# A change to a kernel

A Trainium2 kernel in raw Bass. Each change is traced through the code before it is run; then its result is given, and at the end why.

## The inputs

From the reference program:

~~~python
D_MODEL = 1024
BATCH = 1
SEQ = 1024
DEPTH = 2
DEC_BATCH = 1
DEC_SEQ = 32
PAST_LEN = 512
CHUNK = 64
N_EVEN = (DEPTH + 1) // 2
N_ODD = DEPTH // 2
SSM_WIDTH = D_MODEL // 2
SSM_GROUP = 16
SSM_GROUPS = SSM_WIDTH // SSM_GROUP
SSM_STATE = 64
DT_MIN = 1e-3
DT_MAX = 1e-1
HEAD_DIM = 64
N_HEADS = (D_MODEL // 2) // HEAD_DIM
N_KV_HEADS = 2
GQ = N_HEADS // N_KV_HEADS
WINDOW = 128
WINDOW_CHUNKS = WINDOW // CHUNK
ROPE_THETA = 10000.0
EVEN_IN = SSM_WIDTH + (N_HEADS + 2 * N_KV_HEADS) * HEAD_DIM
CONV_WIDTH = 3
N_MEM = 256
X_HEADS = 4
X_HEAD_DIM = D_MODEL // X_HEADS
D_FF = 2816
EPS = 1e-6
NEG = -1e30
kernel_name = 'hybrid_s5_swa_shortconv_stream_step'
F32 = jnp.float32
~~~

The reference program's inputs, by name, type and shape:

~~~text
x_prompt: float32 [1, 1024, 1024]
x_sample: float32 [1, 32, 1024]
mem_prompt: float32 [1, 256, 1024]
cache_win_k: float32 [1, 1, 128, 2, 64]
cache_win_v: float32 [1, 1, 128, 2, 64]
state_ssm_re: float32 [1, 1, 32, 64]
state_ssm_im: float32 [1, 1, 32, 64]
state_conv_mix: float32 [1, 1, 2, 1024]
state_conv_ffn: float32 [2, 1, 2, 2816]
cache_mem_k: float32 [2, 1, 256, 4, 256]
cache_mem_v: float32 [2, 1, 256, 4, 256]
norm_mix: float32 [2, 1024]
norm_xattn: float32 [2, 1024]
norm_ffn: float32 [2, 1024]
norm_final: float32 [1024]
w_in_even: float32 [1, 1024, 1280]
w_out_even: float32 [1, 1024, 1024]
ssm_a_re: float32 [1, 32, 64]
ssm_a_im: float32 [1, 32, 64]
ssm_log_dt: float32 [1, 32, 64]
ssm_b_re: float32 [1, 32, 64, 16]
ssm_b_im: float32 [1, 32, 64, 16]
ssm_c_re: float32 [1, 32, 16, 64]
ssm_c_im: float32 [1, 32, 16, 64]
ssm_d: float32 [1, 32, 16]
w_glu: float32 [1, 512, 512]
attn_sinks: float32 [1, 8]
w_in_odd: float32 [1, 1024, 3072]
conv_mix_w: float32 [1, 3, 1024]
w_out_odd: float32 [1, 1024, 1024]
xattn_wq: float32 [2, 1024, 1024]
xattn_wkv: float32 [2, 1024, 2048]
xattn_wo: float32 [2, 1024, 1024]
ffn_w_up: float32 [2, 1024, 5632]
ffn_conv_w: float32 [2, 3, 2816]
ffn_w_down: float32 [2, 2816, 1024]
~~~

## The kernel

This version passes the check below. Parts that the changes do not touch are left out, as marked.

~~~python
from contextlib import ExitStack
import numpy as np
import concourse.bass as bass
from concourse import mybir
F32, F32R, I32 = mybir.dt.float32, mybir.dt.float32r, mybir.dt.int32
ALU = mybir.AluOpType
ACT = mybir.ActivationFunctionType
AX = mybir.AxisListType
P = 128
D, KT = 1024, 8
SEQ, DEC = 1024, 32
NCH, CW = 3, 354
TW = NCH * CW
S0 = TW - DEC
# ... lines 15 to 17 left out
CK, NCK = 8, SEQ // 8
CC = NCK + 1 + DEC // CK
# ... lines 20 to 27 stand in the diff
N0, T0 = {}, {}
_n = _t = 0
for _name, _b, _tl in PHASES:
    N0[_name], T0[_name] = _n, _t
# ... lines 32 to 36 left out
for _name, _w in [("g_mix0", 8), ("g_x0", 8), ("g_f0", 8), ("g_mix1", 8), ("g_x1", 8), ("g_f1", 8), ("g_fin", 8),
                  ("cm_w", 24), ("cm_s", 16), ("cf_w0", 66), ("cf_s0", 44), ("cf_w1", 66), ("cf_s1", 44),
                  ("sink", 8), ("a_re", 16), ("a_im", 16), ("log_dt", 16), ("h0_re", 16), ("h0_im", 16)]:
# ... lines 40 to 46 stand in the diff
        self.sem, self.n = sem, len(names)
        self.k = {x: i + 1 for i, x in enumerate(names)}
    def at(self, name, i=0):
        return self.sem, i * self.n + self.k[name]
GAIN = {"inp": "g_mix0", "x0": "g_x0", "f0": "g_f0", "c1": "g_mix1", "x1": "g_x1", "f1": "g_f1", "fin": "g_fin"}
QSLOT = {"k": 0, "q0": 1, "q1": 0, "q2": 1, "q3": 0}
# ... lines 53 to 59 left out
def build(nc, a):
    with ExitStack() as ctx:
        cursor = [16512]
        def place(name, shape, dt=F32, offset=None):
            size = (4 * int(np.prod(shape[1:])) + 31) // 32 * 32
            if offset is None:
                offset = cursor[0]
                cursor[0] += size
            return nc.alloc_sbuf_tensor_at(name, shape, dt, offset=(offset + 31) // 32 * 32)
        def region(start, limit):
            start = (start + 31) // 32 * 32
            pos = [start]
            def put(name, shape, dt=F32):
                t = place(name, shape, dt, offset=pos[0])
                pos[0] += (4 * int(np.prod(shape[1:])) + 31) // 32 * 32
                assert pos[0] <= limit, (name, pos[0] - limit)
                return t
            return put
# ... lines 78 to 88 left out
        hh_off = cursor[0]
        HH = place("HH", [P, 2, TW], F32R)
        HL = place("HL", [P, 2, TW], F32R)
        hh_end = cursor[0]
        rstd_off = cursor[0]
        RSTD = place("RSTD", [P, TW])
# ... lines 95 to 101 left out
        arena, end = cursor[0], 229344
        put = region(arena, end)
# ... lines 104 to 107 left out
        WX = place("WX", [P, 2, BLK], offset=arena)
        WHX = put("WHX", [P, 2, BLK], F32R)
        WLX = [put("WLX0", [P, BLK], F32R), place("WLX1", [P, BLK], F32R, offset=rstd_off + 4 * TW)]
        XR = place("XR", [P, KT, TW], offset=x_end - 4 * KT * TW)
        put = region(16512, xh_off)
        PR, PI = put("PR", [P, 16, 8, 16]), put("PI", [P, 16, 8, 16])
# ... lines 114 to 131 stand in the diff
        put = region(16512, xh_off)
        MR2 = put("MR2", [P, KT, NMEM])
        WK = [put(f"WK{x}", [P, BLK]) for x in range(6)]
        put = region(arena, end)
        UJ = put("UJ", [P, 4, CK, CC])
        Q = put("Q", [P, 4, TW])
        KB = put("KB", [P, 1408])
        VB = put("VB", [P, 11, P])
# ... lines 140 to 144 left out
        KS = place("KS", [P, 512], offset=vtt_off)
# ... lines 146 to 148 left out
        put = region(hh_off, hh_end)
        COS, SIN = put("COS", [P, TW]), put("SIN", [P, TW])
        QR = put("QR", [P, 2, TW])
        UG = place("UG", [P, 32, CC], offset=arena)
        SB = place("SB", [P, 2, 8, 256], offset=wh_off)
        PT = place("PT", [P, 8, 2, P], offset=rstd_off)
        put = region(xh_off, x_end)
# ... lines 156 to 161 left out
        put = region(hh_off, hh_end)
        S1, S2 = put("S1", [P, 16, NCK + DEC // CK]), put("S2", [P, 16, NCK + DEC // CK])
        GY = place("GY", [P, 4, TW], offset=hh_off)
        put = region(arena + 4 * 4 * CK * CC, end)
        GH, GL = put("GH", [P, 4, TW], F32R), put("GL", [P, 4, TW], F32R)
        put = region(arena, end)
# ... lines 168 to 176 left out
        put = region(arena + (2 * 4 * TW + 31) // 32 * 32, end)
# ... lines 178 to 183 left out
        PS = ctx.enter_context(nc.psum_tensor("PS", [P, 8, 512], F32))
# ... lines 185 to 189 left out
        def kv_slot(s):
            return (WR[:, s, :], WH[:, s, :], WL[:, s, :]) if s < 2 else (WX[:, s - 2, :], WHX[:, s - 2, :], WLX[s - 2][:])
# ... lines 192 to 202 left out
        w_hi, w_lo = sem("w_hi"), sem("w_lo")
        tile_done = sem("tile_done")
        kv_copy, kv_out = sem("kv_copy"), [sem(f"kv_out{x}") for x in range(2)]
# ... lines 206 to 209 left out
        par_vec, par_pe, par_act = (sem("par_" + x) for x in ("vec", "pe", "act"))
        c_ld, b_ld, d_ld = sem("par_c_load"), sem("par_b_load"), sem("par_d_load")
        zero_out, rot_out, cm_out, tm_out = sem("zeros_out"), sem("rotations_out"), sem("cm_out"), sem("tm_out")
# ... lines 213 to 216 left out
        n_act, n_sum, n_lo, n_tot, n_rs = {}, {}, {}, {}, {}
        for q in NORMS:
            n_act[q] = Steps(sem(f"norm_{q}_act"), [s + str(m) for m in range(KT) for s in ({"inp": ["sq", "hi"], "fin": ["sq"]}.get(q, ["sq", "hi"]))])
# ... lines 220 to 223 left out
        add = {q: sem(f"add_{q}") for q in ADDS}
# ... lines 225 to 234 left out
        ivec = Steps(sem("inp_vec"), names)
        iact = Steps(sem("inp_act"), [x + s for x in INP for s in {"u": "PS", "V": "ab"}.get(x[0], "")])
        zeroed, tm_made = sem("mixer_zeroed"), sem("tm_made")
        mix_ld, uj_out, ug_in = sem("mix_loads"), sem("u_to_dram"), sem("u_by_group")
# ... lines 239 to 242 left out
        ab_act = Steps(sem("values_act"), ["PTa", "PTb", "YB"])
        ab_vec = Steps(sem("values_vec"), ["sum", "rec", "PTc", "PTd", "OS"])
        ab_pe = Steps(sem("values_pe"), ["PTa", "PTb", "PTc", "PTd", "PV", "OT"])
        ssm_ld, cm_ld = sem("ssm_loads"), sem("ssm_cm_load")
# ... lines 247 to 249 left out
        y_out, y_in, small_out = sem("y_to_dram"), sem("y_back"), sem("new_state_out")
# ... lines 251 to 265 left out
            xp[l] = Steps(sem(f"x{l}_pe"), skew([("S", 0), ("T", 2)], 11, {4: "Vs", 8: "Va"}, "Vb"))
# ... lines 267 to 282 left out
        mark = {"H": 26, "S": 30, "inp": KT - 1}
        block = ctx.enter_context(nc.Block())
        @block.vector
        def _(dv):
            def chain(s):
                count = [0]
                def do(ins):
                    count[0] += 1
                    ins.then_inc(s, 1)
                    dv.wait_ge(s, count[0])
                    return count[0]
# ... lines 294 to 298 left out
            for h in range(2):
                k = slice(4 * h, 4 * h + 4)
                dv.wait_ge(mem_hi, h + 1)
                dv.tensor_tensor(ML[:, k, :], MR[:, k, :], MH[:, k, :].bitcast(F32), ALU.subtract).then_inc(mem_lo, 1)
            def kv_low(n):
                raw, h, l = kv_slot(n % 4)
                dv.wait_ge(w_hi, n + 1)
                dv.tensor_tensor(l, raw, h.bitcast(F32), ALU.subtract).then_inc(w_lo, 1)
            step = chain(par_vec)
            low, spent = [0], [0]
# ... lines 309 to 315 stand in the diff
                return done
            for _ in range(2):
                kv_low(low[0])
                low[0] += 1
            dv.wait_ge(ld, 16)
            R = [AS[:, k, :] for k in range(17)]
# ... lines 322 to 344 left out
            def angles():
# ... lines 346 to 361 left out
                do(dv.tensor_scalar(p, z, CCOS[0], None, ALU.mult))
                for c in CCOS[1:]:
# ... lines 364 to 372 stand in the diff
                                        op0=ALU.mult, op1=ALU.subtract).then_inc(n_lo[q], 1)
            def last_adds(ph, first_tile, nxt):
                for m in range(KT + 1):
                    if m < KT:
                        dv.wait_ge(tile_done, first_tile + m)
                        dv.wait_ge(add[ph], ADDS[ph] - 2 * KT + m + 1)
# ... lines 379 to 401 stand in the diff
                return [x[:, 0:16 * w].rearrange("p (t w) -> p t w", t=16) for x in tmp]
            def first_powers():
                do(dv.memset(AR[:, :, 0], 1.0))
                do(dv.memset(AI[:, :, 0], 0.0))
                do(dv.tensor_tensor(AR[:, :, 1], rho, cs, ALU.mult))
                do(dv.tensor_tensor(AI[:, :, 1], rho, sn, ALU.mult))
                for w in (1, 2, 4):
                    cmul(AR[:, :, w + 1:2 * w + 1], AI[:, :, w + 1:2 * w + 1], AR[:, :, 1:w + 1], AI[:, :, 1:w + 1],
                         AR[:, :, w:w + 1].to_broadcast([P, 16, w]), AI[:, :, w:w + 1].to_broadcast([P, 16, w]), *temps(w), w=16 * w)
                do(dv.tensor_tensor(RHO8[:], rho, rho, ALU.mult))
                for _ in range(2):
                    do(dv.tensor_tensor(RHO8[:], RHO8[:], RHO8[:], ALU.mult))
                for i in range(3):
                    o = (ERP[:, :, 1], EIP[:, :, 1]) if i == 2 else (cs, sn)
                    cmul(*o, cs, sn, cs, sn, *R[12:16])
                do(dv.memset(ERP[:, :, 0], 1.0))
                do(dv.memset(EIP[:, :, 0], 0.0))
            def rotations(widths):
                for w in widths:
                    cmul(ERP[:, :, w + 1:2 * w + 1], EIP[:, :, w + 1:2 * w + 1], ERP[:, :, 1:w + 1], EIP[:, :, 1:w + 1],
                         ERP[:, :, w:w + 1].to_broadcast([P, 16, w]), EIP[:, :, w:w + 1].to_broadcast([P, 16, w]), *temps(w), w=16 * w)
                return step.count[0]
            def pw(x, j):
                return x[:, :, j:j + 8].unsqueeze(3).to_broadcast([P, 16, 8, 16])
            def ch(x):
                return x[:].unsqueeze(2).to_broadcast([P, 16, 8, 16])
# ... lines 428 to 439 stand in the diff
                nr, den, d2, fr, fi, q1, q2 = R[10:17]
                ai = AI[:, :, 1]
                do(dv.tensor_scalar(nr, AR[:, :, 1], -1.0, None, ALU.add))
                do(dv.tensor_tensor(den, lr, lr, ALU.mult))
                do(dv.tensor_tensor(d2, li, li, ALU.mult))
                do(dv.tensor_tensor(den, den, d2, ALU.add))
                do(dv.reciprocal(den, den))
                do(dv.tensor_tensor(q1, nr, lr, ALU.mult))
                do(dv.tensor_tensor(q2, ai, li, ALU.mult))
                do(dv.tensor_tensor(fr, q1, q2, ALU.add))
                do(dv.tensor_tensor(fr, fr, den, ALU.mult))
                do(dv.tensor_tensor(q1, ai, lr, ALU.mult))
                do(dv.tensor_tensor(q2, nr, li, ALU.mult))
                do(dv.tensor_tensor(fi, q1, q2, ALU.subtract))
                do(dv.tensor_tensor(fi, fi, den, ALU.mult))
                def b16(x):
                    return x.unsqueeze(2).to_broadcast([P, 16, 16])
                dv.wait_ge(c_ld, 32)
                do(dv.memset(CRD[:], 0.0))
                do(dv.memset(NCID[:], 0.0))
                for q in range(2):
                    r, c = slice(64 * q, 64 * q + 64), slice(16 * q, 16 * q + 16)
                    do(dv.tensor_copy(CRD[r, :, c], CR[r]))
                    do(dv.tensor_scalar(NCID[r, :, c], CI[r], -1.0, None, ALU.mult))
                dv.wait_ge(b_ld, 32)
                t = [T3[:].rearrange("p t i c -> p (t i c)")[:, 256 * k:256 * k + 256].rearrange("p (t w) -> p t w", t=16) for k in range(4)]
                cmul(BBR[:], BBI[:], b16(fr), b16(fi), BR[:], BI[:], *t)
            def powers_re():
                do(dv.tensor_tensor(PR[:], pw(AR, 0), ch(BBR), ALU.mult))
                do(dv.tensor_tensor(T3[:], pw(AI, 0), ch(BBI), ALU.mult))
                do(dv.tensor_tensor(PR[:], PR[:], T3[:], ALU.subtract))
            def powers_im():
                do(dv.tensor_tensor(PI[:], pw(AR, 0), ch(BBI), ALU.mult))
                do(dv.tensor_tensor(T3[:], pw(AI, 0), ch(BBR), ALU.mult))
                mark["P"] = do(dv.tensor_tensor(PI[:], PI[:], T3[:], ALU.add))
            def impulse_rows():
                dv.wait_ge(par_kr, 1)
# ... lines 477 to 489 stand in the diff
                    if x in ("q2", "q3"):
                        dv.wait_ge(*ivec.at({"q2": "rot_q0", "q3": "rot_q1"}[x]))
                    dv.tensor_tensor(tiled(QR[:, QSLOT[x], :]), ps, tiled(RSTD[:]), ALU.mult).then_inc(ivec.sem, 1)
                elif x == "v":
# ... lines 494 to 505 stand in the diff
                    dst = LNV[:] if y == "k" else Q[:, int(y[1]), :]
                    qr = QR[:, QSLOT[y], :]
                    dv.tensor_tensor(tiled(dst), ps, tiled(SIN[:]), ALU.mult).then_inc(ivec.sem, 1)
                    dv.wait_ge(*ivec.at(y))
                    dv.tensor_tensor(qr, qr, COS[:], ALU.mult).then_inc(ivec.sem, 1)
                    dv.wait_ge(*ivec.at("cos_" + y))
                    if y == "k":
                        dv.tensor_tensor(KB[:, P:P + SEQ], LNV[:, 0:SEQ], qr[:, 0:SEQ], ALU.add).then_inc(ivec.sem, 1)
# ... lines 514 to 538 stand in the diff
                if scores:
                    if not (isinstance(k, int) and k < 2):
                        dv.wait_ge(*ab_pe.at("PTd", k - 2))
                    for b in range(4):
                        dv.wait_ge(*aa_pe.at(f"S{b}", k))
                        dv.scalar_tensor_tensor(out=SB[0:nq, s, 2 * b:2 * b + 2, :], in0=PS[0:nq, b, :].rearrange("p (h k) -> p h k", h=2),
                                                scalar=0.125, in1=MASK[0:nq, kind, :].unsqueeze(1).to_broadcast([nq, 2, 256]),
# ... lines 546 to 556 left out
                if scores:
# ... lines 558 to 560 left out
                    dv.tensor_tensor(SMX[0:nq, s, 0:8], SMX[0:nq, s, 0:8], col("sink", 0, 8)[0:nq], ALU.max).then_inc(aa_vec.sem, 1)
                    dv.wait_ge(*aa_vec.at("maxs", k))
                    dv.tensor_scalar(SMX[0:nq, s, 8:16], SMX[0:nq, s, 0:8], -1.0, None, ALU.mult).then_inc(aa_vec.sem, 1)
                    dv.tensor_tensor(SMX[0:nq, s, 40:48], col("sink", 0, 8)[0:nq], SMX[0:nq, s, 0:8], ALU.subtract).then_inc(aa_vec.sem, 1)
                if values:
                    dv.wait_ge(*ab_pe.at("PV", j))
# ... lines 567 to 581 stand in the diff
                for lo, w, init in ((1, NCK, None), (NCK + 2, DEC // CK, ("h0_re", "h0_im"))):
                    for t in range(8 * half, 8 * half + 8):
# ... lines 584 to 590 stand in the diff
            dv.wait_ge(ssm_rot, mark["S"])
            dv.memset(GY[:, :, SEQ:S0], 0.0).then_inc(glu_vec.sem, 1)
            for j in range(4):
                dv.wait_ge(*glu_act.at(f"bh{j}"))
                dv.tensor_tensor(XL[:, j, :], Q[:, j, :], XH[:, j, :].bitcast(F32), ALU.subtract).then_inc(glu_vec.sem, 1)
# ... lines 596 to 617 left out
            def cross(l, prev, nxt):
# ... lines 619 to 629 left out
                def split(i):
# ... lines 631 to 637 left out
                def attend(i, more=True):
                    tile = i * 10 + (t0 + 3)
                    for k in range(12):
                        t = k
                        if t < 9:
                            nq = query_tile(t)[0]
# ... lines 644 to 650 left out
                        if 0 <= t < 9:
                            nq = query_tile(t)[0]
# ... lines 653 to 657 left out
                        if 0 <= t < 9:
                            nq, c0, _ = query_tile(t)
# ... lines 660 to 712 left out
            def ffn(l, nxt):
# ... lines 714 to 732 left out
                def low(g, e):
# ... lines 734 to 761 left out
            def conv(nxt):
# ... lines 763 to 792 left out
                def group(g, t):
                    def between():
                        for m in range(KT):
                            dv.wait_ge(tile_done, t + (2 + m))
                            if not isinstance(g, int):
                                dv.wait_ge(add[q], g * 8 + (m - 15))
                            dv.tensor_tensor(tiled(X[:, m, :]), tiled(X[:, m, :]), pset((1 + m) % 2), ALU.add).then_inc(add[q], 1)
# ... lines 800 to 816 left out
        def _(pe):
# ... lines 818 to 854 left out
            def impulses():
                pe.wait_ge(par_vec, mark["P"])
# ... lines 857 to 859 left out
                    mm = pe.matmul(o, PI[:, t].rearrange("p i c -> p (i c)"), NCID[:, t, :], start=False, stop=True, skip_group_check=True)
                mm.then_inc(par_kr, 1)
# ... lines 862 to 870 stand in the diff
            def quad(part, q, first=False):
                for s in range(4):
                    pe.wait_ge(w_lo, q * 4 + (s + 1))
                    _, h, l = kv_slot(s)
                    if part % 2 == 0:
                        if not (first and s < 2):
                            pe.wait_ge(kv_copy, q * 4 + (s - 1))
# ... lines 878 to 896 left out
            pe.wait_ge(kv_copy, 16)
            evac = {x: iact.at("VTb") if x == "VT" else ivec.at("sin_" + x[1:] if x[0] == "R" else x) for x in INP}
            n = N0["inp"]
            for j, x in enumerate(INP):
# ... lines 901 to 907 stand in the diff
                    for t in range(9):
                        w = P if t < 8 else DEC
                        c0 = t * P if t < 8 else S0
                        mm = pe.transpose(PS[0:w, 3 * s + t // 4, (t % 4) * P:(t % 4 + 1) * P], VTT[:, c0:c0 + w], IDENT[:])
                    mm.then_inc(tile_done, 1)
                elif x[0] == "R":
                    pe.wait_ge(*ivec.at(x[1:]))
                    if x == "Rk":
# ... lines 916 to 918 left out
                    mm.then_inc(tile_done, 1)
                else:
                    tile_a(n, n % 2, s, split="inp" if j == 0 else None, rest="inp" if j == 1 else None)
# ... lines 922 to 928 stand in the diff
                    pe.wait_ge(m2_ld, 16)
                    if p:
# ... lines 931 to 941 left out
            def att(k, s, nq=P, values=True, scores=True, vb=None, pair=None):
# ... lines 943 to 976 left out
                if pair is not None:
                    kv_pair(pair, 3)
# ... lines 979 to 982 left out
            def values(k):
                if isinstance(k, int):
# ... lines 985 to 998 stand in the diff
                    if k >= 3:
                        pe.wait_ge(ssm_copy, k - 2)
                    for q in range(2):
# ... lines 1002 to 1012 stand in the diff
            pe.wait_ge(*ab_act.at("YB", 8))
            pe.wait_ge(k2_copy, 8)
            for g in range(32):
# ... lines 1016 to 1018 left out
                o = PS[:, b, 0:CC]
# ... lines 1020 to 1024 left out
            for b in range(4):
                pe.wait_ge(*glu_vec.at(f"bl{2 * (b // 2) + 1}"))
                block_b(n + b, b % 2, [(add["out"], max(4 * b + o - 1, 1)) if 4 * b + o >= 2 else (ssm_act, 32) for o in range(4)],
                        H=XH, L=XL, k0=2 * (b // 2))
# ... lines 1029 to 1041 left out
            for b in range(4):
                pe.wait_ge(*glu_vec.at(f"lo{2 * (b // 2) + 1}"))
                block_b(n + b, b % 2, [(add["out"], 16 + 4 * b + o - 1) if 4 * b + o >= 2 else glu_act.at(f"sig{2 + o}") for o in range(4)],
                        H=XH, L=XL, k0=4 + 2 * (b // 2))
            def cross(l):
# ... lines 1047 to 1068 left out
                def attend(i, more=True):
# ... lines 1070 to 1075 left out
                    for k in range(11):
                        t = k
                        if t < 9:
                            nq, c0, st = query_tile(t)
# ... lines 1080 to 1091 left out
                        if 0 <= t < 9:
                            nq = query_tile(t)[0]
# ... lines 1094 to 1219 left out
        def _(sp):
# ... lines 1221 to 1251 left out
            stream(N0["inp"] + 2, N0["outb"] + 2)
            sp.wait_ge(tile_done, T0["outb"])
            sp.wait_ge(rot_out, 32)
            for t, nm in ((ER, "er"), (EI, "ei"), (TMR, "tm")):
                if nm == "tm":
                    sp.wait_ge(*ivec.at("rot_q3"))
                    sp.wait_ge(par_vec, mark["C"])
# ... lines 1259 to 1269 stand in the diff
                for b in range(2):
                    sp.dma_start(WK[2 * (p % 3) + b][:], a["w"][KV_LATER + 2 * p + b]).then_inc(k2_ld[p % 3], 16)
# ... lines 1272 to 1295 left out
        def _(pool):
# ... lines 1297 to 1299 left out
            def sum_squares(q, m):
# ... lines 1301 to 1304 left out
                else:
                    pool.wait_ge(n_sum[q], m)
                    pool.tensor_tensor(RSTD[:], RSTD[:], sq, ALU.add).then_inc(n_sum[q], 1)
            done = [0]
            def blocks(upto):
                lo, hi = done[0] // 2, upto // 2
                with pool.Fori(lo, hi) as i:
# ... lines 1312 to 1322 stand in the diff
                rot[0] += 1
                ins.then_inc(ssm_rot, 1)
                pool.wait_ge(ssm_rot, rot[0])
            rot = [0]
            segments = ((1, NCK, 0), (NCK + 2, DEC // CK, NCK))
# ... lines 1328 to 1355 left out
            def memory_blocks(l, n):
                def low():
# ... lines 1358 to 1383 left out
        def _(act):
            def hi_block(n, s):
                act.wait_ge(w_raw[s], (n - s) * 8 + (16 - 8 * N0["inp"]))
                act.activation(WH[:, s, :], WR[:, s, :], ACT.Copy).then_inc(w_hi, 1)
            def step(n, s, tiles):
                act.wait_ge(tile_done, tiles)
                hi_block(n + 2, s)
# ... lines 1391 to 1399 stand in the diff
                    if m >= 2:
                        act.wait_ge(n_sum[q], m - 1)
                    act.activation(SQ[:, m % 2, :], X[:, m, :], ACT.Square).then_inc(n_act[q].sem, 1)
                if q != "fin":
                    act.activation(XH[:, m, :], X[:, m, :], ACT.Copy, scale=col(GAIN[q], m)).then_inc(n_act[q].sem, 1)
# ... lines 1405 to 1414 left out
            def kv_hi(s, q):
                act.wait_ge(kv_raw[s], q * 16 + 16)
                raw, h, _ = kv_slot(s)
                act.activation(h, raw, ACT.Copy).then_inc(w_hi, 1)
            def kv_block(part, q, s):
# ... lines 1420 to 1424 left out
                if part % 2 == 0:
                    act.activation(KVS[:, part % 2, bass.ds(q * 4 + (s - 8 * part), 1), :].rearrange("p o m -> p (o m)"),
                                   PS[:, 3 * (s % 2), 0:NMEM], ACT.Copy).then_inc(kv_copy, 1)
                elif s % 2:
                    for mt in range(2):
                        act.activation(KVS[:, part % 2, bass.ds(q * 4 + (s - 1 - 8 * part), 2), mt * P:(mt + 1) * P],
                                       PS[:, VALUE_BANKS[s // 2][mt], 0:256].rearrange("p (b c) -> p b c", b=2), ACT.Copy).then_inc(kv_copy, 1)
            def input_powers():
                act.wait_ge(tile_done, T0["outb"])
                for k in range(8):
                    act.wait_ge(par_pe, k + 1)
                    act.activation(BT[:, k // 4, 4 * (k % 4):4 * (k % 4) + 4, :].rearrange("p t c -> p (t c)"),
                                   PS[:, 4 + k % 4, :], ACT.Copy).then_inc(par_act, 1)
            for s in range(4):
                kv_hi(s, 0)
            for t, nm in ((CR, "c_re"), (CI, "c_im")):
                act.dma_start(t[:], a[nm]).then_inc(c_ld, 16)
            for part in range(2):
                for q in (2 * part, 2 * part + 1):
                    for s in range(4):
                        b = 4 * q + s
                        kv_block(part, q, s)
                        if b < KT:
                            act.dma_start(XR[:, b, :], a["x"][:, b, :]).then_inc(x_ld[b], 16)
                        if b in NORM_AT:
                            m = NORM_AT.index(b)
# ... lines 1451 to 1464 stand in the diff
            act.dma_start(VB[:, 9, :], a["past_v"]).then_inc(mix_ld, 16)
            n = N0["inp"]
            for j, x in enumerate(INP):
                if x in INP_BLOCKS:
                    if n < N0["outb"] - 2:
                        step(n, n % 2, T0["inp"] + j + 1)
                    n += 1
                if j == 0:
                    rstd("inp")
                if x == "VT":
                    s = j % 2
                    act.wait_ge(tile_done, T0["inp"] + j + 1)
# ... lines 1477 to 1494 stand in the diff
                        act.dma_start(a["tm"][r:P, i, :], KR[0:P - r, :]).then_inc(tm_out, 16)
                if x[0] == "u":
                    t = int(x[1])
# ... lines 1498 to 1503 stand in the diff
                    act.dma_start(a["k_new"][:, P:P + DEC], KB[:, 1280:1312]).then_inc(small_out, 16)
                    act.dma_start(a["v_new"][:, 0:P], VTT[:, SEQ - P:SEQ]).then_inc(small_out, 16)
                    act.dma_start(a["v_new"][:, P:P + DEC], VTT[:, S0:TW]).then_inc(small_out, 16)
            def queries(k, nq=P):
                cols = slice(S0, TW) if isinstance(k, int) and k == 8 else slice(k * P, k * P + P) if isinstance(k, int) else bass.ds(k * P, P)
                return Q[:, :, cols]
            def stage(k, nq=P):
# ... lines 1511 to 1513 left out
                act.activation(QS[:, :, 0:nq], queries(k), ACT.Copy).then_inc(aq.sem, 1)
                for g in range(2):
# ... lines 1516 to 1522 stand in the diff
                        act.wait_ge(*ab_pe.at(nm, j))
                        act.activation(PT[:, 2 * b:2 * b + 2, :, 0:nj], PS[:, 4 + b, :].rearrange("p (h k q) -> p h k q", h=2, k=2)[:, :, :, 0:nj],
# ... lines 1525 to 1532 stand in the diff
                        act.activation(SB[0:nq, s, h, :], SB[0:nq, s, h, :], ACT.Exp, bias=SMX[0:nq, s, 8 + h:9 + h],
                                       accum_out=SMX[0:nq, s, 16 + h:17 + h]).then_inc(aa_act.sem, 1)
                    act.activation(SMX[0:nq, s, 24:32], SMX[0:nq, s, 40:48], ACT.Exp).then_inc(aa_act.sem, 1)
                if values:
                    act.wait_ge(*ab_pe.at("OT", j))
                    act.nop(nofuse=True)
                    act.activation(Q[:, :, S0:TW] if not scores else queries(j), PS[:, 4, :].rearrange("p (j q) -> p j q", j=4)[:, :, 0:nj],
                                   ACT.Copy).then_inc(ab_act.sem, 1)
            def kv_evac(p):
                act.wait_ge(k2_done, p + 1)
                if p:
                    act.wait_ge(k2_out, 16 * p)
                else:
                    act.wait_ge(small_out, 64)
                o = PS[:, 7, :] if p < 4 else PS[:, 7, :].rearrange("p (m b c) -> p b m c", m=2, b=2)
# ... lines 1548 to 1573 stand in the diff
            for g in range(32):
                act.wait_ge(ssm_y, 1 + g)
                act.activation(UG[:, g, :], PS[:, g % 8, 0:CC], ACT.Copy).then_inc(ssm_act, 1)
            act.wait_ge(ssm_act, 32)
            act.wait_ge(ssm_rot, mark["S"])
            for j in range(4):
                act.activation(XH[:, j, :], Q[:, j, :], ACT.Copy).then_inc(glu_act.sem, 1)
# ... lines 1581 to 1618 left out
            def cross(l, nxt):
# ... lines 1620 to 1636 left out
                def attend(i, more=True):
# ... lines 1638 to 1641 left out
                    for k in range(11):
                        t = k
                        if t < 9:
                            nq = query_tile(t)[0]
# ... lines 1646 to 1651 left out
                        if 0 <= t < 9:
                            nq, c0, _ = query_tile(t)
# ... lines 1654 to 1757 left out
def _layout(i):
# ... lines 1759 to 1765 left out
    pair = np.array([h * 64 + d for j in range(4) for h in (j, j + 4) for d in range(64)])
    we = f["w_in_even"][0]
    u, q, k, v = we[:, :512], we[:, 512:1024][:, pair], we[:, 1024:1152], we[:, 1152:1280]
    inp = {"k": kblocks(k)[0], "v": kblocks(v)[0]}
# ... lines 1770 to 1805 left out
    def put(name, x):
        c, n = COLS[name]
        cols[:, c:c + n] = x.reshape(P, n)
    for nm, key in (("mix", "norm_mix"), ("x", "norm_xattn"), ("f", "norm_ffn")):
# ... lines 1810 to 1818 left out
    for nm, key in (("a_re", "ssm_a_re"), ("a_im", "ssm_a_im"), ("log_dt", "ssm_log_dt")):
# ... lines 1820 to 1891 left out
~~~

## The check

Each version is built for the chip and then run in the instruction-level simulator with its race detector on. The run must end, and the outputs must be finite and agree with the reference within bounds. A version can fail by a data race, a semaphore race, a deadlock, NaN or inf, wrong values, a read of memory that it has not written, or a refusal by the build. The simulator fills memory that was never written with NaN and refuses most reads of bytes that still belong to an earlier tile.

## Change 1, to the kernel above

~~~diff
--- before.py
+++ after.py
@@ -20,8 +20,8 @@
 NEG = -1e30
 BLK = 1024
 VALUE_BANKS = ((4, 5), (0, 3))
-KV_DVE = 12
-NORM_AT = (5, 6, 8, 9, 10, 11, 12, 13)
+KV_PACED = 12
+NORM_AT = (2, 4, 5, 6, 7, 8, 9, 11)
 KV_LATER = 16
 PHASES = [("kv", 16, 16), ("inp", 10, 16), ("outb", 4, 16), ("glu", 2, 4), ("outa", 4, 16), ("x0", 16, 40), ("f0", 66, 132),
           ("c1", 32, 56), ("x1", 16, 40), ("f1", 66, 132)]
@@ -40,7 +40,7 @@
     COLS[_name] = (_c, _w)
     _c += _w
 NCOL = _c
-INP = ["k", "v", "Rk", "q0", "VT", "q1", "Rq0", "q2", "Rq1", "q3", "Rq2", "u0", "Rq3", "u1", "u2", "u3"]
+INP = ["u0", "u1", "u2", "u3", "k", "v", "Rk", "q0", "VT", "q1", "Rq0", "q2", "Rq1", "q3", "Rq2", "Rq3"]
 INP_BLOCKS = [x for x in INP if x[0] != "R" and x != "VT"]
 class Steps:
     def __init__(self, sem, names):
@@ -114,18 +114,18 @@
         er_off = 16512 + 2 * 4 * 16 * P
         ERP, EIP = put("ERP", [P, 16, NCK + 1]), put("EIP", [P, 16, NCK + 1])
         AI = put("AI", [P, 16, 9])
-        SQN = place("SQN", [P, 2, TW], offset=er_off)
+        SQN = place("SQN", [P, KT, TW], offset=16512)
         T1, T2 = place("T1", [P, 16, 8, 16], offset=er_off), place("T2", [P, 16, 8, 16], offset=er_off + 4 * 16 * P)
-        put = region(arena, arena + 4 * 4 * CK * CC)
+        q_off = arena + 4 * 4 * CK * CC
+        put = region(q_off, q_off + 4 * 4 * TW)
         T3 = put("T3", [P, 16, 8, 16])
         BBR, BBI = put("BBR", [P, 16, 16]), put("BBI", [P, 16, 16])
         CRD, NCID = put("CRD", [P, 16, 32]), put("NCID", [P, 16, 32])
         BR, BI = put("BR", [P, 16, 16]), put("BI", [P, 16, 16])
-        T4 = place("T4", [P, 16, 8, 16], offset=hh_off)
-        put = region(hh_off + 2 * 4 * TW, hh_end)
-        KR, DD = put("KR", [P, 512]), put("DD", [16, 512])
+        KR = place("KR", [P, 512], offset=q_off + 4 * (16 * P + 2 * 256 + 2 * 512))
         put = region(end - 4128, end)
         CR, CI = put("CR", [P, 16, 16]), put("CI", [P, 16, 16])
+        DD = place("DD", [16, 512], offset=end - 4128)
         AS = put("AS", [P, 17, 16])
         ASI = put("ASI", [P, 16], I32)
         AR = put("AR", [P, 16, 9])
@@ -309,7 +309,7 @@
             def do(ins, w=16):
                 done = step(ins)
                 spent[0] += 200 + 1.2 * w
-                if spent[0] >= 1300 and low[0] < KV_DVE:
+                if spent[0] >= 1300 and low[0] < KV_PACED:
                     kv_low(low[0])
                     low[0] += 1
                     spent[0] = 0
@@ -364,9 +364,6 @@
                     do(dv.scalar_tensor_tensor(out=p, in0=p, scalar=c, in1=z, op0=ALU.add, op1=ALU.mult))
                 do(dv.scalar_tensor_tensor(out=cs, in0=p, scalar=1.0, in1=sg, op0=ALU.add, op1=ALU.mult))
             angles()
-            while low[0] < KV_DVE:
-                kv_low(low[0])
-                low[0] += 1
             def norm_lo(q, m):
                 dv.wait_ge(*n_act[q].at(f"hi{m}"))
                 dv.scalar_tensor_tensor(out=XL[:, m, :], in0=(XR if q == "inp" else X)[:, m, :], scalar=col(GAIN[q], m), in1=XH[:, m, :].bitcast(F32),
@@ -379,23 +376,29 @@
                         dv.tensor_tensor(tiled(X[:, m, :]), tiled(X[:, m, :]), pset(m % 2), ALU.add).then_inc(add[ph], 1)
                     if m >= 1 and nxt != "fin":
                         norm_lo(nxt, m - 1)
+            split = 0
+            for n in range(low[0] - 1, N0["inp"]):
+                if n >= low[0]:
+                    kv_low(n)
+                while split < KT and NORM_AT[split] + 4 <= n:
+                    norm_lo("inp", split)
+                    split += 1
+            assert split == KT
+            low[0] = N0["inp"]
             do_sum = chain(n_sum["inp"])
-            for m in range(KT):
-                norm_lo("inp", m)
-                if m == 1:
-                    do_sum(dv.tensor_tensor(RSTD[:], SQN[:, 0, :], SQN[:, 1, :], ALU.add))
-                elif m:
-                    do_sum(dv.tensor_tensor(RSTD[:], RSTD[:], SQN[:, m % 2, :], ALU.add))
+            do_sum(dv.tensor_tensor(RSTD[:], SQN[:, 0, :], SQN[:, 1, :], ALU.add))
+            for m in range(2, KT):
+                do_sum(dv.tensor_tensor(RSTD[:], RSTD[:], SQN[:, m, :], ALU.add))
             assert mark["inp"] == do_sum.count[0]
             zero = chain(zeroed)
-            dv.wait_ge(kv_copy, 16)
-            dv.wait_ge(tile_done, N0["inp"])
-            for s in kv_out:
-                dv.wait_ge(s, 16)
-            zero(dv.memset(KB[:, 0:P], 0.0))
-            zero(dv.memset(KB[:, 1312:1408], 0.0))
-            zero(dv.memset(VB[:, 0, :], 0.0))
-            mark["Z"] = zero(dv.memset(VB[:, 10, :], 0.0))
+            def zero_pads():
+                dv.wait_ge(kv_copy, 16)
+                for s in kv_out:
+                    dv.wait_ge(s, 16)
+                zero(dv.memset(KB[:, 0:P], 0.0))
+                zero(dv.memset(KB[:, 1312:1408], 0.0))
+                zero(dv.memset(VB[:, 0, :], 0.0))
+                mark["Z"] = zero(dv.memset(VB[:, 10, :], 0.0))
             tt = [T[:].rearrange("p t i c -> p (t i c)") for T in (PR, PI)]
             tmp = [tt[0][:, 0:1024], tt[0][:, 1024:2048], tt[1][:, 0:1024], tt[1][:, 1024:2048]]
             def temps(w):
@@ -428,12 +431,12 @@
             def readout_re():
                 dv.wait_ge(rot_out, 32)
                 do(dv.tensor_tensor(T1[:], pw(AR, 1), ch(CR), ALU.mult))
-                do(dv.tensor_tensor(T4[:], pw(AI, 1), ch(CI), ALU.mult))
-                do(dv.tensor_tensor(T1[:], T1[:], T4[:], ALU.subtract))
+                do(dv.tensor_tensor(T3[:], pw(AI, 1), ch(CI), ALU.mult))
+                do(dv.tensor_tensor(T1[:], T1[:], T3[:], ALU.subtract))
             def readout_im():
                 do(dv.tensor_tensor(T2[:], pw(AI, 1), ch(CR), ALU.mult))
-                do(dv.tensor_tensor(T4[:], pw(AR, 1), ch(CI), ALU.mult))
-                do(dv.tensor_tensor(T2[:], T2[:], T4[:], ALU.add))
+                do(dv.tensor_tensor(T3[:], pw(AR, 1), ch(CI), ALU.mult))
+                do(dv.tensor_tensor(T2[:], T2[:], T3[:], ALU.add))
                 mark["C"] = do(dv.tensor_scalar(T2[:], T2[:], -1.0, None, ALU.mult))
             def input_weights():
                 lr, li = col("a_re", 0, 16), col("a_im", 0, 16)
@@ -477,13 +480,22 @@
                 do(dv.tensor_copy(KR[:], PS[:, 6, :]))
                 dv.wait_ge(d_ld, 16)
                 mark["K"] = do(dv.tensor_tensor(KR[0:16, :], KR[0:16, :], DD[:], ALU.add))
+            first_powers()
             for j, x in enumerate(INP):
                 ps = pset(j % 2)
                 if x != "VT":
                     dv.wait_ge(tile_done, T0["inp"] + j + 1)
                 if j == 0:
                     dv.wait_ge(n_rs["inp"], 6)
+                if x == "Rk":
                     dv.wait_ge(mix_ld, 96)
+                    dv.wait_ge(*iact.at("u3S"))
+                if x == "Rq3":
+                    dv.wait_ge(tm_out, 16 * CK)
+                if x == "q3":
+                    dv.wait_ge(small_out, 64)
+                    dv.wait_ge(tile_done, T0["inp"] + INP.index("VT") + 1)
+                    mark["KS"] = zero(dv.memset(KS[:], 0.0))
                 if x in ("k", "q0", "q1", "q2", "q3"):
                     if x == "q1":
                         dv.wait_ge(*ivec.at("rotS_k"))
@@ -494,12 +506,9 @@
                     dv.tensor_tensor(tiled(VTT[:]), ps, tiled(RSTD[:]), ALU.mult).then_inc(ivec.sem, 1)
                 elif x[0] == "u":
                     t = int(x[1])
-                    if t == 1:
-                        dv.wait_ge(small_out, 64)
-                        dv.wait_ge(tile_done, T0["inp"] + INP.index("VT") + 1)
-                        mark["KS"] = zero(dv.memset(KS[:], 0.0))
                     zero(dv.memset(UJ[:, t, :, NCK:NCK + 1], 0.0))
-                    dv.wait_ge(*(ivec.at("rotS_k") if t == 0 else iact.at(f"u{t - 1}S")))
+                    if t:
+                        dv.wait_ge(*iact.at(f"u{t - 1}S"))
                     dv.tensor_tensor(tiled(LNV[:]), ps, tiled(RSTD[:]), ALU.mult).then_inc(ivec.sem, 1)
                 elif x[0] == "R":
                     y = x[1:]
@@ -514,25 +523,22 @@
                         dv.tensor_tensor(KB[:, 1280:1312], LNV[:, S0:TW], qr[:, S0:TW], ALU.add).then_inc(ivec.sem, 1)
                     else:
                         dv.tensor_tensor(dst, dst, qr, ALU.add).then_inc(ivec.sem, 1)
-                if x == "k":
-                    first_powers()
-                elif x == "v":
-                    rotations((1, 2, 4, 8, 16))
+                if x == "u0":
+                    rotations((1, 2, 4, 8, 16, 32))
+                elif x == "u1":
+                    mark["E"] = rotations((64,))
+                    zero_pads()
+                elif x == "u2":
+                    input_weights()
+                elif x == "u3":
+                    powers_re()
+                elif x == "k":
+                    powers_im()
                 elif x == "Rk":
-                    rotations((32,))
+                    readout_re()
                 elif x == "q0":
-                    mark["E"] = rotations((64,))
-                elif x == "q1":
-                    input_weights()
-                elif x == "q2":
-                    powers_re()
-                elif x == "q3":
-                    powers_im()
-                elif x == "Rq3":
-                    readout_re()
-                elif x == "u1":
                     readout_im()
-                elif x == "u2":
+                elif x == "Rq0":
                     impulse_rows()
             def att(k, s, nq=P, kind=1, values=True, scores=True):
                 j, z, nj = k - 1, 1 - s, P
@@ -567,15 +573,13 @@
                     dv.wait_ge(*ab_vec.at("rec", j))
                     dv.tensor_tensor(OS[0:nj, :].rearrange("p (h d) -> p h d", h=8), PS[0:nj, 6, :].rearrange("p (h d) -> p h d", h=8),
                                      SMX[0:nj, z, 48:56].unsqueeze(2).to_broadcast([nj, 8, 64]), ALU.mult).then_inc(ab_vec.sem, 1)
-            att(0, 0, kind=0, values=False)
-            att(1, 1)
-            att(2, 0)
             dv.memset(HR[:, :, 0], 0.0).then_inc(ssm_scan, 1)
             dv.memset(HI[:, :, 0], 0.0).then_inc(ssm_scan, 1)
             for k in range(32):
                 dv.wait_ge(ssm_v, k + 1)
                 dv.tensor_copy((HR, HI)[k % 2][:, k // 2, 1:CC + 1], PS[:, 4 + k % 3, 0:CC]).then_inc(ssm_copy, 1)
-            for k in (3, 4, 5):
+            att(0, 0, kind=0, values=False)
+            for k in (1, 2, 3):
                 att(k, k % 2)
             dv.wait_ge(ssm_rot, 12)
             for half in range(2):
@@ -584,7 +588,9 @@
                         for s, h, nm in ((S1, HR, 0), (S2, HI, 1)):
                             dv.tensor_tensor_scan(h[:, t, lo:lo + w], RHO8[:, t:t + 1].to_broadcast([P, w]), s[:, t, 0 if init is None else NCK:][:, 0:w],
                                                   col(init[nm], t) if init else 0.0, ALU.mult, ALU.add).then_inc(ssm_scan, 1)
-                att(6 + half, half)
+                att(4 + half, half)
+            for k in (6, 7):
+                att(k, k % 2)
             att(8, 0, nq=DEC, kind=2)
             att(9, 1, scores=False)
             dv.wait_ge(*ab_act.at("YB", 8))
@@ -862,9 +868,9 @@
             def transposes():
                 for ri in range(2):
                     for tq in range(4):
-                        b = 4 + (4 * ri + tq) % 4
-                        if 4 * ri + tq >= 4:
-                            pe.wait_ge(par_act, 4 * ri + tq - 3)
+                        b = 6 + tq % 2
+                        if 4 * ri + tq >= 2:
+                            pe.wait_ge(par_act, 4 * ri + tq - 1)
                         for t in range(4):
                             mm = pe.transpose(PS[:, b, t * P:(t + 1) * P], (PR, PI)[ri][:, 4 * tq + t].rearrange("p i c -> p (i c)"), IDENT[:])
                         mm.then_inc(par_pe, 1)
@@ -901,7 +907,7 @@
                 s = j % 2
                 if j >= 2:
                     pe.wait_ge(*evac[INP[j - 2]])
-                if x == "u1":
+                if x == "q1":
                     impulses()
                 if x == "VT":
                     pe.wait_ge(*ivec.at("v"))
@@ -922,7 +928,6 @@
                     n += 1
                     if j == 0:
                         norm_total("inp", (0, 1))
-            pe.wait_ge(*ivec.at("u3"))
             def kv_pair(p, piece):
                 if piece == 0:
                     pe.wait_ge(k2_ld[p % 3], 32 * (p // 3) + 32)
@@ -985,14 +990,11 @@
                     return lambda kt: VB[:, k + kt, :]
                 return lambda kt: VB[:, bass.ds(k + kt, 1), :].rearrange("p o d -> p (o d)")
             pe.wait_ge(par_vec, mark["K"])
-            att(0, 0, values=False)
             transposes()
             pe.wait_ge(par_act, 8)
-            att(1, 1, vb=values(0))
-            att(2, 0, vb=values(1), pair=0)
-            pe.wait_ge(ssm_ld, 48)
             pe.wait_ge(ug_in, 128)
-            pe.wait_ge(*ab_act.at("YB", 1))
+            for x in ("sin_q2", "sin_q3"):
+                pe.wait_ge(*ivec.at(x))
             for t in range(16):
                 for ri in range(2):
                     k = 2 * t + ri
@@ -1002,11 +1004,14 @@
                         mm = pe.matmul(PS[64 * q:64 * q + 64, 4 + k % 3, 0:CC], BT[:, ri, t, 64 * q:64 * q + 64], UG[:, 2 * t + q, :],
                                        start=True, stop=True)
                     mm.then_inc(ssm_v, 1)
+            att(0, 0, values=False)
             pe.wait_ge(ssm_copy, 32)
+            for k in (1, 2):
+                att(k, k % 2, vb=values(k - 1), pair=k - 1)
             for k in range(3, 8):
-                att(k, k % 2, vb=values(k - 1), pair=k - 2)
-            att(8, 0, nq=DEC, vb=values(7), pair=6)
-            att(9, 1, scores=False, vb=values(9), pair=7)
+                att(k, k % 2, vb=values(k - 1), pair=k - 1)
+            att(8, 0, nq=DEC, vb=values(7), pair=7)
+            att(9, 1, scores=False, vb=values(9))
             pe.wait_ge(ssm_rot, mark["H"])
             pe.wait_ge(cm_ld, 32)
             pe.wait_ge(tm_made, 1)
@@ -1259,11 +1264,6 @@
                     sp.wait_ge(tm_out, 16 * CK)
                     sp.wait_ge(zero_out, 16 * 11)
                 sp.dma_start(t[:], a[nm]).then_inc(ssm_ld, 16)
-            sp.wait_ge(*iact.at("u3S"))
-            sp.dma_start(a["uj"].rearrange("(t g) c j k -> (g c) t (j k)", g=8), UJ[:].rearrange("p t j c -> p t (j c)")).then_inc(uj_out, 16)
-            sp.wait_ge(uj_out, 16)
-            for r in range(CK):
-                sp.dma_start(UG[16 * (7 - r):16 * (7 - r) + 16, :, :], a["uj"].rearrange("g c j k -> j c g k")[r]).then_inc(ug_in, 16)
             sp.wait_ge(par_act, 8)
             sp.wait_ge(cm_out, 64)
             def kv_load(p):
@@ -1312,11 +1312,7 @@
                     for s in (0, 1):
                         lo_block(i * 2 + s, s)
                 done[0] = upto
-            pool.wait_ge(w_lo, KV_DVE)
-            for n in range(KV_DVE, N0["inp"]):
-                raw, h, l = kv_slot(n % 4)
-                pool.wait_ge(w_hi, n + 1)
-                pool.tensor_tensor(l, raw, h.bitcast(F32), ALU.subtract).then_inc(w_lo, 1)
+            pool.wait_ge(w_lo, N0["inp"])
             done[0] = N0["inp"]
             blocks(N0["outb"])
             def do(ins):
@@ -1391,9 +1387,7 @@
             def norm_tile(q, m, x_final):
                 act.wait_ge(*x_final)
                 if q == "inp":
-                    if m >= 2:
-                        act.wait_ge(n_sum[q], max(1, m - 2))
-                    act.activation(SQN[:, m % 2, :], XR[:, m, :], ACT.Square).then_inc(n_act[q].sem, 1)
+                    act.activation(SQN[:, m, :], XR[:, m, :], ACT.Square).then_inc(n_act[q].sem, 1)
                     act.activation(XH[:, m, :], XR[:, m, :], ACT.Copy, scale=col(GAIN[q], m)).then_inc(n_act[q].sem, 1)
                     return
                 if q != "inp":
@@ -1451,14 +1445,14 @@
                             norm_tile("inp", m, (x_ld[m], 16))
                 act.wait_ge(kv_copy, 8 * part + 8)
                 act.dma_start(a["memkv"][part], KVS[:, part % 2].rearrange("p b m -> p (b m)")).then_inc(kv_out[part], 16)
-            for t, nm in ((BR, "b_re"), (BI, "b_im")):
-                act.dma_start(t[:], a[nm]).then_inc(b_ld, 16)
             act.wait_ge(ld, 32)
             act.wait_ge(ready, 2)
             act.dma_start(COS[:], a["cos"]).then_inc(mix_ld, 16)
             act.dma_start(SIN[:], a["sin"]).then_inc(mix_ld, 16)
             for s in kv_out:
                 act.wait_ge(s, 16)
+            for t, nm in ((BR, "b_re"), (BI, "b_im")):
+                act.dma_start(t[:], a[nm]).then_inc(b_ld, 16)
             act.dma_start(ROT[:], a["rot"]).then_inc(mix_ld, 16)
             act.dma_start(MASK[:], a["mask"]).then_inc(mix_ld, 16)
             act.dma_start(KB[:, 1152:1280], a["past_k"]).then_inc(mix_ld, 16)
@@ -1477,18 +1471,21 @@
                     act.wait_ge(zeroed, mark["Z"])
                     act.activation(VB[:, 1:9, :].rearrange("p (b s) c -> p b (s c)", b=2), PS[:, 3 * s:3 * s + 2, :], ACT.Copy).then_inc(iact.sem, 1)
                     act.activation(VB[0:DEC, 10, :], PS[0:DEC, 3 * s + 2, 0:P], ACT.Copy).then_inc(iact.sem, 1)
-                if x == "q2":
+                if x == "u3":
                     act.wait_ge(par_vec, mark["E"])
                     for d, t in ((a["er"], ERP), (a["ei"], EIP)):
                         act.dma_start(d, t[:]).then_inc(rot_out, 16)
-                if x == "u1":
-                    act.wait_ge(*ivec.at("rot_q3"))
+                if x == "q0":
+                    act.wait_ge(uj_out, 16)
+                    for r in range(CK):
+                        act.dma_start(UG[16 * (7 - r):16 * (7 - r) + 16, :, :], a["uj"].rearrange("g c j k -> j c g k")[r]).then_inc(ug_in, 16)
+                if x == "q1":
+                    act.wait_ge(par_vec, mark["C"])
                     act.dma_start(DD[:], a["d_diag"]).then_inc(d_ld, 16)
-                if x == "u3":
-                    act.wait_ge(par_vec, mark["C"])
                     for ri, t in enumerate((T1, T2)):
                         for h in range(2):
                             act.dma_start(pair_rows(ri, h, h), t[64 * h:64 * h + 64].rearrange("p t j h -> p t (j h)")).then_inc(cm_out, 16)
+                if x == "q3":
                     act.wait_ge(par_vec, mark["K"])
                     for i in range(CK):
                         r = 16 * (7 - i)
@@ -1498,6 +1495,9 @@
                     act.wait_ge(*ivec.at(x))
                     act.activation(UJ[:, t, :, 0:NCK], LNV[:, 0:SEQ].rearrange("p (c j) -> p j c", j=CK), ACT.Copy).then_inc(iact.sem, 1)
                     act.activation(UJ[:, t, :, NCK + 1:CC], LNV[:, S0:TW].rearrange("p (c j) -> p j c", j=CK), ACT.Copy).then_inc(iact.sem, 1)
+                if x == "u3":
+                    act.wait_ge(*iact.at("u3S"))
+                    act.dma_start(a["uj"].rearrange("(t g) c j k -> (g c) t (j k)", g=8), UJ[:].rearrange("p t j c -> p t (j c)")).then_inc(uj_out, 16)
                 if x == "q1":
                     act.wait_ge(*ivec.at("rotS_k"))
                     act.dma_start(a["k_new"][:, 0:P], KB[:, 1024:1152]).then_inc(small_out, 16)
@@ -1516,7 +1516,7 @@
                     r = slice(64 * g, 64 * g + 64)
                     act.activation(KS[r, 256 * g:256 * g + 256], KB[r, 1152:1408] if nq < P else KB[r, k * P:k * P + 256] if isinstance(k, int)
                                    else KB[r, bass.ds(k * P, 256)], ACT.Copy).then_inc(aq.sem, 1)
-            def att(k, s, nq=P, values=True, scores=True, then=P, between=None):
+            def att(k, s, nq=P, values=True, scores=True, then=P):
                 j, z, nj = k - 1, 1 - s, P if scores else DEC
                 if values:
                     for b, nm in enumerate(("PTa", "PTb")):
@@ -1525,8 +1525,6 @@
                                        ACT.Copy).then_inc(ab_act.sem, 1)
                 if then:
                     stage(k + 1, then)
-                if between:
-                    between()
                 if scores:
                     act.wait_ge(*aa_vec.at("ds", k))
                     for h in range(8):
@@ -1548,26 +1546,25 @@
                 act.activation(KV2[:] if p < 4 else KV2[:].rearrange("p (b m c) -> p b m c", b=2, m=2), o, ACT.Copy).then_inc(k2_copy, 1)
                 act.wait_ge(k2_copy, p + 1)
                 act.dma_start(a["memkv"][2 + p // 4][:, (p % 4) * 512:(p % 4) * 512 + 512], KV2[:]).then_inc(k2_out, 16)
+            input_powers()
             act.wait_ge(*ivec.at("rot_q3"))
             act.wait_ge(*iact.at("VTb"))
             act.wait_ge(zeroed, mark["KS"])
             stage(0)
-            att(0, 0, values=False, between=input_powers)
+            att(0, 0, values=False)
             att(1, 1)
-            att(2, 0)
             kv_evac(0)
             act.wait_ge(ssm_ld, 48)
             act.activation(TM[:].rearrange("p g (j h) -> p j g h", j=CK), TMR[:].rearrange("p j (g h) -> p j g h", g=32),
                            ACT.Copy).then_inc(tm_made, 1)
-            for k in range(3, 7):
+            for k in range(2, 7):
                 att(k, k % 2)
-                kv_evac(k - 2)
+                kv_evac(k - 1)
             att(7, 1, then=DEC)
-            kv_evac(5)
+            kv_evac(6)
             att(8, 0, nq=DEC, then=0)
-            kv_evac(6)
+            kv_evac(7)
             att(9, 1, scores=False, then=0)
-            kv_evac(7)
             act.wait_ge(*ab_pe.at("PTd", 8))
             for s in (0, 1):
                 hi_block(N0["outb"] + s, s)
~~~

### Trace

1. Hunks in order.
- Constants: `KV_PACED`, new `NORM_AT`, new `INP` order with the u blocks first.
- SBUF: `SQN` becomes [P,8,TW] at 16512. T3, BBR/BBI, CRD/NCID, BR/BI and KR move over `Q`. DD moves over CR/CI. T4 goes.
- DVE: low halves and `norm_lo` interleave, the sums come last, `zero_pads` becomes a function, and the SSM steps sit at new INP items.
- DVE attention: scan copies come before att(0).
- PE: transposes use banks `6 + tq % 2`, impulses run at q1, the attention order changes.
- SP: the uj/UG transfers move to ACT.
- Pool: the kv low halves move to DVE.
- ACT: squares lose their `n_sum` wait, the b_re/b_im loads move, DMA triggers move, and `input_powers()` runs before `stage(0)`.

2. Does SQN fit and stay ordered? TW = 3*354 = 1062, so SQN takes 8*4248 = 33984 B, 16512..50496. PR/PI end at 32896, ERP/EIP at 49408, AI at 49984. `xh_off` and the kv buffers are on left-out lines. ACT writes slot m once. DVE sums only after `norm_lo` has waited for hi0..hi7. The sum count is 1 + 6 = 7 = `mark["inp"]`. `first_powers` follows the chained sums. The printed order holds.

3. Can the split loop stall? If low[0] = 12, n starts at 11 and takes m with NORM_AT+4 <= 11, which is m = 0..4. Then n=12 takes m=5 (8+4), n=13 takes m=6, n=15 takes m=7 (11+4). The assert holds. XR[7] is loaded at b=7, before its norm at b=11. hi(m) is produced at ACT block b, which needs no low half past b+4. Pool's `w_lo` wait for 16 is met by DVE. No stall.

4. Do the Q overlays hold? From q_off: T3 0..8192, BBR/BBI to 10240, CRD/NCID to 14336, BR/BI to 16384, KR 14336..16384, Q3 12744..16992. `input_weights` follows `zero_pads`, which waits for both `kv_out`. T3's last use is `readout_im` at q0, before Rq0 writes Q0. CRD is read by impulses at q1. `impulse_rows` after Rq0 waits `par_kr`, before Rq2 writes Q2. KR is drained by `tm_out`, awaited at Rq3. DD lands on CR/CI only after `mark["C"]`. Closed.

5. Does the INP order deadlock? Indices: u0..u3 0-3, k 4, v 5, Rk 6, q0 7, VT 8, q1 9, Rq0 10, q2 11, Rq1 12, q3 13, Rq2 14, Rq3 15. PE at 9 needs P, from DVE at 4. DVE at 10 needs `par_kr` from PE at 9 and `d_ld` from ACT at 9, which needs C from DVE at 7. DVE at 13 needs `small_out` 64, issued by ACT at 9. DVE at 15 needs `tm_out`, issued by ACT at 13 after K from DVE at 10. All point backwards. QR slots: q2 waits rot_q0 (10), q3 waits rot_q1 (12). The zeroed counts are u0, u1, then Z=6, u2, u3, KS=9, met in order. LNV at Rk waits u3S. COS/SIN wait moved to Rk is ahead of their first use.

6. Transpose banks. PE writes `b = 6 + tq % 2`; k = 4*ri+tq gives banks 6,7,6,7,6,7,6,7, with wait `par_act` >= k-1 for k >= 2. Does the consumer follow? ACT's printed `input_powers` reads `PS[:, 4 + k % 4, :]`, giving banks 4,5,6,7,4,5,6,7. No hunk changes that line. At k=0 PE puts the product in bank 6 and ACT copies bank 4 to BT[:,0,0:4]. At k=1 the product is in bank 7 and ACT copies bank 5. At k=2 and k=3 banks 6 and 7 match. At k=4 and k=5 the fault repeats.

7. What does bank 4 hold at k=0? The input tiles use `pset(j%2)`, three banks from 3*s. The last odd item is Rq3 (j=15), so banks 3..5 hold it, and a chunk is CW = 354 columns. The kv value copies read only columns 0:256 of banks 4 and 5. VT is at j=8, s=0, banks 0..2, so its 512-wide packing does not touch bank 4. The only full-width writer of banks 4 and 5 before this point used to be these transposes. On the printed lines columns 354..511 of banks 4 and 5 are unwritten, though tile_a and norm_total are partly left out. Thus ACT copies stale rotation values and, in the tail, the simulator's NaN fill into BT.

8. Does this reach a result? PE multiplies `BT[:, ri, t, ...]` for t = 0..7 by UG. t=3 uses columns 384..511 of the copied bank, all in the unwritten tail. HR/HI receive that, then the scans, the y product and the new state. A non-finite value follows; if a hidden line had filled the tail, the values would be wrong but finite.

9. Does a race come earlier? PE writes of bank 4 precede `par_pe` on PE's in-order matmuls. DVE's `sin_q3` read of banks 3..5 has no printed order with ACT's read of bank 4 at k=0. The Trainium skill's PSUM page counts read against read on one bank and quadrant as a collision. It depends on timing: DVE first awaits `tm_out`. PE's later writes to banks 4..6 await `par_act` 8, `sin_q2` and `sin_q3`.

10. Remaining places. uj goes out on ACT after u3S, and UG loads follow `uj_out` at q0 and write the arena start, UJ's own bytes, after that DMA completed. The scan copies wait `ssm_v`. att pairs 0..7 match kv_evac(0..7) in order.

11. Forecast: the mismatch of banks 6/7 written against 4/5 read is certain on every schedule. Its first visible form should be NaN from the unwritten bank tails; a bank conflict with `sin_q3` or merely wrong values are the alternatives.

Verdict before the run: it produces NaN or inf (chance of passing: 4 in 100).

### Result

The version read memory that it had not written, or went out of bounds.

~~~text
RuntimeError: Attempt to read data for psum tensor PS (id: 1) accessed memory that's partially uninitialized
~~~

## Trying a fix

Steps 6 to 8 found it. The message's PSUM tensor PS is what `input_powers` reads as `4 + k % 4`; banks 4 and 5 hold 354-column chunks, leaving full-bank reads partially uninitialized. ACT must read the banks that `transposes` now writes, 6 and 7.

~~~diff
--- before.py
+++ after.py
@@ -1429,5 +1429,5 @@
                     act.wait_ge(par_pe, k + 1)
                     act.activation(BT[:, k // 4, 4 * (k % 4):4 * (k % 4) + 4, :].rearrange("p t c -> p (t c)"),
-                                   PS[:, 4 + k % 4, :], ACT.Copy).then_inc(par_act, 1)
+                                   PS[:, 6 + k % 2, :], ACT.Copy).then_inc(par_act, 1)
             for s in range(4):
                 kv_hi(s, 0)
~~~

With k = 4 * ri + tq, `6 + k % 2` equals the producer's `6 + tq % 2`. Four 128-column transposes fill each bank, and PE's `par_act` wait of k - 1 protects reuse. ACT no longer reads bank 4 beside `sin_q3`. The patch adds no count and no space. The remaining risk is a later race in the reordered SSM and attention, among overlays on left-out lines, so a pass is likely but not certain. Chance of passing: 82 in 100.

The patched version passed the check.

The patched version passed, so the bank mismatch is cured and the reordered passes met no further fault; it was not run on a chip. Each copy now reads the bank that holds the product of its own trip, and no wait is added. With two banks instead of four, `transposes` waits from its third product on, as change 1 already had it. The printed code shows no other place to mend.

## Why change 1 failed

The rule comes from the code: `par_pe` and `par_act` order the trips but carry no bank, so the producer's and the consumer's bank formulas must agree trip by trip. Before the change PE wrote `4 + (4 * ri + tq) % 4`, the very bank that ACT read.

A chip would be harmed (not run): half of `BT`, at k=0,1,4,5, would take stale PSUM contents, and the SSM results would be wrong. The Trainium skill's PSUM page says that contents persist from earlier kernels.

The trace in hindsight. The trace had the cause right, but not the form of failure. Steps 6 and 7 decided it: written banks 6/7 against read banks 4/5, with tails 354..511 unwritten.

The last part of step 7, that ACT copies "in the tail, the simulator's NaN fill into BT", is false: the simulator refuses this ACT read of `PS`, which covers unwritten bytes, so that copy is never made. Step 8, "A non-finite value follows", is false for the same reason: nothing from the tail reaches `BT`. Step 11, "first visible form should be NaN", and the verdict, "it produces NaN or inf", fail likewise: the first form is the refused read.

Step 7 left open whether hidden `tile_a` or `norm_total` lines fill the tail; the message settles that part of a read `PS` range was unwritten. Step 2 left the `xh_off` limit to unseen lines.

Step 9's possible `sin_q3` conflict in bank 4 did not show. The patched version does not have it, because ACT there reads banks 6 and 7.

To carry over. When a change moves a producer to other PSUM banks, list bank by trip for both the writer and every reader, and compare the columns written with the columns read. If a read covers PSUM columns that were never written, expect this simulator to refuse the read before any NaN spreads.
